# A change to a kernel

A Trainium2 kernel in Tile for eight cores. Each change is traced through the code before it is run; then its result is given, and at the end why.

## The inputs

From the reference program:

~~~python
D_MODEL = 1024
BATCH = 1
SEQ = 256
DEPTH = 1
MOBA_HEADS = 8
MOBA_HEAD_DIM = 64
MOBA_BLOCK = 256
MOBA_TOPK = 3
MOBA_Q_CHUNK = 64
DIFF_HEADS = 4
DIFF_HEAD_DIM = 64
ATTN_Q_BLOCK = 128
ROPE_THETA = 10000.0
N_GROUPS = 4
EXPERTS_PER_GROUP = 8
N_EXPERTS = N_GROUPS * EXPERTS_PER_GROUP
EXPERT_TOPK = 2
D_EXPERT = 512
NORM_EPS = 1e-6
NEG_INF = -1e30
MOBA_WIDTH = MOBA_HEADS * MOBA_HEAD_DIM
DIFF_QK_WIDTH = DIFF_HEADS * 2 * DIFF_HEAD_DIM
DIFF_V_WIDTH = DIFF_HEADS * 2 * DIFF_HEAD_DIM
_SEGMENTS = (MOBA_WIDTH, MOBA_WIDTH, MOBA_WIDTH, DIFF_QK_WIDTH, DIFF_QK_WIDTH, DIFF_V_WIDTH, D_MODEL, D_MODEL)
IN_WIDTH = sum(_SEGMENTS)
IN_SPLITS = tuple(int(s) for s in np.cumsum(_SEGMENTS)[:-1])
kernel_name = 'hybrid_moba_diffattn_hmoe_adaln'
_drawn_inputs = setup_float32
def setup_float32(seed: int = 0) -> dict:
    key = jax.random.key(0)
    ks = jax.random.split(key, 24)
    D = D_MODEL
    def nrm(k, shape, scale):
        return jax.random.normal(k, shape, jnp.float32) * scale
    return {
        'x': nrm(ks[0], (BATCH, SEQ, D), 1.0),
        'c': nrm(ks[1], (BATCH, D), 1.0),
        'w_ada': nrm(ks[2], (DEPTH, D, 6 * D), 0.5 * D ** -0.5),
        'b_ada': nrm(ks[3], (DEPTH, 6 * D), 0.02),
        'norm1_g': 1.0 + nrm(ks[4], (DEPTH, D), 0.02),
        'w_in': nrm(ks[5], (DEPTH, D, IN_WIDTH), D ** -0.5),
        'lambda_q1': nrm(ks[6], (DEPTH, DIFF_HEAD_DIM), 0.1),
        'lambda_k1': nrm(ks[7], (DEPTH, DIFF_HEAD_DIM), 0.1),
        'lambda_q2': nrm(ks[8], (DEPTH, DIFF_HEAD_DIM), 0.1),
        'lambda_k2': nrm(ks[9], (DEPTH, DIFF_HEAD_DIM), 0.1),
        'diff_subln_g': 1.0 + nrm(ks[10], (DEPTH, 2 * DIFF_HEAD_DIM), 0.02),
        'w_proj_moba': nrm(ks[11], (DEPTH, MOBA_WIDTH, D), MOBA_WIDTH ** -0.5),
        'w_proj_diff': nrm(ks[12], (DEPTH, DIFF_V_WIDTH, D), DIFF_V_WIDTH ** -0.5),
        'w_out': nrm(ks[13], (DEPTH, D, D), D ** -0.5),
        'norm2_g': 1.0 + nrm(ks[14], (DEPTH, D), 0.02),
        'w_group': nrm(ks[15], (DEPTH, D, N_GROUPS), D ** -0.5),
        'b_group': nrm(ks[16], (DEPTH, N_GROUPS), 0.01),
        'w_expert': nrm(ks[17], (DEPTH, D, N_EXPERTS), D ** -0.5),
        'b_expert': nrm(ks[18], (DEPTH, N_EXPERTS), 0.01),
        'w_gate': nrm(ks[19], (DEPTH, N_EXPERTS, D, D_EXPERT), D ** -0.5),
        'w_up': nrm(ks[20], (DEPTH, N_EXPERTS, D, D_EXPERT), D ** -0.5),
        'w_down': nrm(ks[21], (DEPTH, N_EXPERTS, D_EXPERT, D), D_EXPERT ** -0.5),
        'final_g': 1.0 + nrm(ks[22], (D,), 0.02),
    }
def setup_float32(seed=0):
    import zlib
    import numpy as np
    out = dict(_drawn_inputs(seed))
    spreads = {}
    factors = {'b_ada': 2.98,
     'norm1_g': 7.835,
     'lambda_q1': 64.0,
     'lambda_k1': 5.392,
     'lambda_q2': 4.232,
     'lambda_k2': 8.0,
     'diff_subln_g': 8.0,
     'norm2_g': 5.443,
     'b_group': 8.0,
     'b_expert': 8.0,
     'final_g': 8.065}
    for name, (base, spread) in spreads.items():
        noise = np.random.default_rng([zlib.crc32(name.encode()), seed]).standard_normal(out[name].shape)
        drawn = base * np.exp(spread * noise) if base else spread * noise
        out[name] = jnp.asarray(drawn.astype(out[name].dtype))
    for name, factor in factors.items():
        out[name] = (out[name] * factor).astype(out[name].dtype)
    return out
def setup_inputs():
    return {k: jnp.asarray(v).astype(jnp.bfloat16) for k, v in setup_float32(0).items()}
~~~

## The kernel

This version passes the check below.

~~~python
import numpy as np
from concourse import mybir, bass
from concourse.masks import make_identity, make_causal_mask, make_upper_triangular
AX = ("core_a", "core_b", "hbm")
GROUPS = [list(range(8))]
f32 = mybir.dt.float32
f16 = mybir.dt.float16
bf = mybir.dt.bfloat16
ALU = mybir.AluOpType
ACTF = mybir.ActivationFunctionType
XAX = mybir.AxisListType.X
def input_shard_spec():
    return {
        "w_ada": (None, AX, None),
        "c": (None, AX),
        "w_gate": (None, AX, None, None),
        "w_up": (None, AX, None, None),
        "w_down": (None, AX, None, None),
    }
def bc(ap, axis, n):
    a = ap.unsqueeze(axis)
    shape = list(a.shape)
    shape[axis] = n
    return a.broadcast_to(shape)
def rope_consts():
    inv = 1.0 / (10000.0 ** (np.arange(0, 64, 2, dtype=np.float32) / 64))
    ang = np.arange(256, dtype=np.float32)[None, :] * inv[:, None].astype(np.float32)
    cos, sin = np.cos(ang), np.sin(ang)
    return np.stack([cos, sin], 1).astype(np.float32)
def kernel(tc, ins, outs):
    nc = tc.nc
    V, A, G, PE, SP = nc.vector, nc.scalar, nc.gpsimd, nc.tensor, nc.sync
    out = outs[0]
    def mm(o, l, r, s, e):
        return nc.tensor.matmul(o, l, r, start=s, stop=e)
    def exchange(pairs, **kw):
        with tc.collective(replica_groups=GROUPS, shared_outs=[d[:] for d, _ in pairs], sems=len(pairs)) as cc:
            incs = [cc.remote_dma_broadcast_einops(d[:], s[:], remote_sem=cc.sems[i], **kw) for i, (d, s) in enumerate(pairs)]
            for i, (d, s) in enumerate(pairs):
                cc.wait_inc(cc.sems[i], incs[i], acquire=[d[:]])
    with tc.sbuf_pool(name="sbo", bufs=1) as sbo, tc.sbuf_pool(name="sb", bufs=1) as sb, tc.psum_pool(name="ps", bufs=1) as ps:
        _n = [0]
        KB = 1024
        CAP = 64
        place = {
            "wp": 0, "xg": 0, "ysp0": 4 * KB, "hidb": 4 * KB, "SwTb": 6 * KB, "ysp4": 6 * KB, "ysp6": 7 * KB, "yrp0": 8 * KB, "yrp4": 10 * KB, "yrp6": 11 * KB, "hid": 12 * KB, "fs": 14 * KB,
            "wo": 16 * KB, "ye0": 16 * KB, "ye1": 18 * KB, "sg": 20 * KB, "fo": 24 * KB, "Sg": 28 * KB, "Sw": 29 * KB, "SwT": 30 * KB,
            "hh": 32 * KB, "hl": 36 * KB, "mg": 32 * KB, "x2": 34 * KB, "h2": 35 * KB, "h2h": 36 * KB, "hs0": 37 * KB, "hs1": 38 * KB,
            "ada": 40 * KB, "weu3": 40 * KB, "H0": 48 * KB, "H1": 50 * KB,
            "xs": 53 * KB, "hf": 53 * KB, "weg3": 53 * KB,
            "wi": 61 * KB, "wed3": 61 * KB,
        }
        def T(shape, dt, name):
            _n[0] += 1
            if name in place:
                return sbo.tile(shape, dt, name=f"{name}_{_n[0]}", tag=f"{name}_{_n[0]}", offset=place[name])
            return sb.tile(shape, dt, name=f"{name}_{_n[0]}", tag=f"{name}_{_n[0]}")
        def P(tag, shape, dt=f32):
            _n[0] += 1
            return ps.tile(shape, dt, name=f"p{tag}_{_n[0]}", tag=tag)
        def after(x, *ys):
            for y in ys:
                tc.add_manual_dep(x.ins, y.ins.name, mybir.DependencyInfo(mybir.DependencyClass.NoSync, mybir.DependencyReason.DATA), reason="order")
        pid = SP.partition_id()
        A.preload_act_table_set("natural_log_exp_and_others")
        eps = T([128, 1], f32, "eps")
        V.memset(eps[:], 1e-6)
        def rsqrt(o, i, scale):
            A.activation(o, i, ACTF.Ln, scale=scale, bias=eps[:])
            A.activation(o, o, ACTF.Exp, scale=-0.5)
        chain = []
        def load(o, i, back=None):
            d = SP.dma_start(out=o, in_=i)
            if back:
                if len(chain) >= back:
                    tc.add_manual_dep(d.ins, chain[-back].ins.name, mybir.DependencyInfo(mybir.DependencyClass.Sync, mybir.DependencyReason.DATA), reason="pace")
                chain.append(d)
            return d
        win = ins["w_in"]
        crow = T([1, 128], bf, "crow")
        load(crow[:], ins["c"][:, :])
        ada = T([128, 6144], bf, "ada")
        load(ada[:, 0:2048], ins["w_ada"][0, :, 0:2048])
        xt = T([128, 2, 1024], bf, "xt")
        load(xt[:], ins["x"][0].rearrange("(a p) d -> p a d", p=128))
        vra = T([24, 128], bf, "vra")
        load(vra[0:16, :], ins["b_ada"][0, 0:2048].rearrange("(r p) -> r p", p=128))
        load(vra[16:24, :], ins["norm1_g"][0].rearrange("(r p) -> r p", p=128))
        ropes = T([32, 2, 256], f32, "ropes")
        load(ropes[:], nc.inline_tensor(rope_consts(), name="rope_tab")[:, :, :])
        wi = T([128, 8, 7, 64], bf, "wi")
        for j0, j1 in ((0, 4), (4, 8)):
            rows = win[0, 128 * j0:128 * j1, :].rearrange("(k p) c -> p k c", p=128)
            for i, sg_ in enumerate((0, 3, 1, 4, 2)):
                load(wi[:, j0:j1, i, :], rows[:, :, bass.ds(pid * 64 + 512 * sg_, 64)])
            load(wi[:, j0:j1, 5:7, :].rearrange("p k a c -> p k (a c)"), rows[:, :, bass.ds((pid // 2) * 128 + 2560, 128)])
        load(ada[:, 2048:4096], ins["w_ada"][0, :, 2048:4096], 3)
        vrb = T([57, 128], bf, "vrb")
        load(vrb[0:32, :], ins["b_ada"][0, 2048:6144].rearrange("(r p) -> r p", p=128))
        load(ada[:, 4096:6144], ins["w_ada"][0, :, 4096:6144], 3)
        load(vrb[32:40, :], ins["norm2_g"][0].rearrange("(r p) -> r p", p=128))
        load(vrb[40:41, :], ins["diff_subln_g"][:, :])
        wgt = T([128, 8, 256], bf, "wgt")
        load(wgt[:], win[0, :, bass.ds(pid * 256 + 3072, 256)].rearrange("(k p) c -> p k c", p=128), 3)
        lams = T([1, 4, 64], bf, "lams")
        xo = T([32, 1024], bf, "xo")
        rb = T([1, 36], bf, "rb")
        wrb = T([128, 8, 36], bf, "wrb")
        fgb = T([128, 2, 128], bf, "fgb")
        small = [(lams[:, i, :], ins[n][:, :]) for i, n in enumerate(("lambda_q1", "lambda_k1", "lambda_q2", "lambda_k2"))]
        small += [(xo[:], ins["x"][0, bass.ds(pid * 32, 32), :]), (rb[:, 0:4], ins["b_group"][:, :]), (rb[:, 4:36], ins["b_expert"][:, :])]
        small += [(wrb[:, :, 0:4], ins["w_group"][0].rearrange("(k p) c -> p k c", p=128)), (wrb[:, :, 4:36], ins["w_expert"][0].rearrange("(k p) c -> p k c", p=128))]
        small += [(fgb[32 * c:32 * c + 32], ins["final_g"][:].rearrange("(h c f) -> c h f", h=2, c=4)[c].partition_broadcast(32)) for c in range(4)]
        wp = T([128, 8, 1024], bf, "wp")
        wo = T([128, 8, 1024], bf, "wo")
        for h in range(16):
            n = ("w_proj_moba", "w_proj_diff", "w_out", "w_out")[h // 4]
            load((wp if h < 8 else wo)[:, h % 8, :], ins[n][0, 128 * (h % (8 if h >= 8 else 4)):128 * (h % (8 if h >= 8 else 4)) + 128], 4)
            if h < len(small):
                load(*small[h])
        weg, weu, wed = [], [], []
        def load_gu(e):
            weg.append(T([128, 8, 512], bf, f"weg{e}"))
            weu.append(T([128, 8, 512], bf, f"weu{e}"))
            for w, n in ((weg, "w_gate"), (weu, "w_up")):
                for h in range(4):
                    load(w[e][:, 2 * h:2 * h + 2, :], ins[n][0, e, 256 * h:256 * h + 256].rearrange("(k p) c -> p k c", p=128), 4)
        def load_down(e0):
            for e in (e0, e0 + 1):
                wed.append(T([128, 4, 1024], bf, f"wed{e}"))
            for h in range(2):
                for k in range(2):
                    for e in (e0, e0 + 1):
                        if e0 and h:
                            c = slice(512 + 256 * k, 768 + 256 * k)
                            load(wed[e][:, :, c], ins["w_down"][0, e, :, c].rearrange("(k p) c -> p k c", p=128), 4)
                        else:
                            load(wed[e][:, 2 * k:2 * k + 2, 512 * h:512 * h + 512], ins["w_down"][0, e, 256 * k:256 * k + 256, 512 * h:512 * h + 512].rearrange("(k p) c -> p k c", p=128), 4)
        load_gu(0)
        load_gu(1)
        load_down(0)
        load_gu(2)
        ident = T([128, 128], f32, "ident")
        make_identity(nc, ident[:])
        identb = T([128, 128], bf, "identb")
        G.tensor_copy(identb[:], ident[:])
        ones = T([128, 128], f32, "ones")
        G.memset(ones[:], 1.0)
        onesb = T([128, 1], bf, "onesb")
        G.memset(onesb[:], 1.0)
        cmask = T([128, 384], bf, "cmask")
        G.memset(cmask[:], 0.0)
        make_causal_mask(nc, cmask[:, 0:128], mask_val=-1e30)
        G.tensor_copy(cmask[:, 256:384], cmask[:, 0:128])
        identh = T([128, 128], f16, "identh")
        G.tensor_copy(identh[:], ident[:])
        ustr = T([128, 128], bf, "ustr")
        make_upper_triangular(nc, ustr[:], val=1.0, diag=False)
        uinc = T([128, 128], bf, "uinc")
        make_upper_triangular(nc, uinc[:], val=1.0, diag=True)
        iota_i = T([128, 64], mybir.dt.int32, "iota_i")
        G.iota(iota_i[:], pattern=[[1, 64]], base=1, channel_multiplier=0)
        iota = T([128, 64], f32, "iota")
        G.tensor_copy(iota[:], iota_i[:])
        qsum = T([128, 4, 32], f32, "qsum")
        V.tensor_reduce(qsum[:, 0, :], ident[:].rearrange("p (i t) -> p t i", i=4), XAX, ALU.add)
        for i in range(1, 4):
            G.tensor_copy(qsum[:, i, :], qsum[:, 0, :])
        perm = T([128, 128], f32, "perm")
        G.tensor_copy(perm[:].rearrange("p (h a c) -> p h a c", h=2, a=2)[:, :, 0, :], ident[:].rearrange("p (h a c) -> p h a c", h=2, a=2)[:, :, 1, :])
        G.tensor_copy(perm[:].rearrange("p (h a c) -> p h a c", h=2, a=2)[:, :, 1, :], ident[:].rearrange("p (h a c) -> p h a c", h=2, a=2)[:, :, 0, :])
        zerob = T([128, 512], bf, "zerob")
        G.memset(zerob[:], 0.0)
        rope = T([128, 2, 256], f32, "rope")
        for g in range(4):
            if g % 2:
                G.tensor_copy(rope[32 * g:32 * g + 32], ropes[:])
            else:
                G.tensor_copy(rope[32 * g:32 * g + 32, 0, :], ropes[:, 0, :])
                G.tensor_scalar(rope[32 * g:32 * g + 32, 1, :], ropes[:, 1, :], -1.0, None, ALU.mult)
        pcc = P("a", [128, 1], bf)
        nc.tensor.transpose(pcc[:], crow[:], identb[0:1, 0:1])
        cc_ = T([128, 1], f32, "cc_")
        V.tensor_copy(cc_[:], pcc[:])
        cc_ = cc_[:]
        ce = T([128, 1], f32, "ce")
        cexp = A.activation(ce[:], cc_, ACTF.Exp, scale=-1.0)
        V.tensor_scalar(ce[:], ce[:], 1.0, None, ALU.add)
        V.reciprocal(ce[:], ce[:])
        V.tensor_tensor(ce[:], ce[:], cc_, ALU.mult)
        chl = T([128, 2], f16, "chl")
        V.tensor_copy(chl[:, 0:1], ce[:])
        chl_done = V.tensor_tensor(chl[:, 1:2], ce[:], chl[:, 0:1], ALU.subtract)
        pwm = P("d", [128, 512])
        def warm(n, *prev):
            w = None
            for i in range(n):
                w2 = mm(pwm[:, 0:128], identb[:], identb[:], True, True)
                if w is None and prev:
                    after(w2, *prev)
                w = w2
            return w
        w1 = warm(14)
        def mods_part(c0, n, tag):
            pm = P(tag, [128, n, 2])
            for j in range(n):
                last = mm(pm[:, j, :], ada[:, 128 * (c0 + j):128 * (c0 + j) + 128], chl[:], True, True)
            s = T([128, n], f32, "mods")
            red = V.tensor_reduce(s[:], pm[:], XAX, ALU.add)
            g = T([128, 8, n], f32, "modg")
            exchange([(g, s)], repeat="R P F -> S P R F")
            return g, last, red
        def mods_sum(g, n, bias):
            m = T([128, n], f32, "modm")
            V.tensor_reduce(m[:], g[:].rearrange("p r c -> p c r"), XAX, ALU.add)
            V.tensor_tensor(m[:], m[:], bias, ALU.add)
            return m
        mg1, ml1, mr1 = mods_part(0, 16, "b")
        w2 = warm(40, ml1)
        pva = P("c", [128, 24], bf)
        after(nc.tensor.transpose(pva[:], vra[:], identb[0:24, 0:24]), w2)
        vca = T([128, 24], f32, "vca")
        vcopy = V.tensor_copy(vca[:], pva[:])
        ssq = T([128, 2], f32, "ssq")
        xs = T([128, 2, 1024], f32, "xs")
        xsT = [P(t, [128, 2, 256]) for t in "efgh"]
        after(A.activation(xs[:, 0, :], xt[:, 0, :], ACTF.Square, accum_out=ssq[:, 0:1]), cexp)
        after(V.scalar_tensor_tensor(xs[:, 1, :], xt[:, 1, :], 1.0, xt[:, 1, :], ALU.mult, ALU.mult, accum_out=ssq[:, 1:2]), mr1)
        r1 = T([128, 2], f32, "r1")
        rsqrt(r1[:], ssq[:], 1.0 / 1024)
        A.activation(xs[:, 0, :], xt[:, 0, :], ACTF.Copy, scale=r1[:, 0:1])
        after(vcopy, V.tensor_scalar(xs[:, 1, :], xt[:, 1, :], r1[:, 1:2], None, ALU.mult))
        for j in range(8):
            for a in range(2):
                nc.tensor.transpose(xsT[j // 2][:, j % 2, 128 * a:128 * a + 128], xs[:, a, 128 * j:128 * j + 128], ident[:])
        m1 = mods_sum(mg1, 16, vca[:, 0:16])
        sh1 = m1[:, 0:8]
        A1 = T([128, 8], f32, "A1")
        V.scalar_tensor_tensor(A1[:], m1[:, 8:16], 1.0, vca[:, 16:24], ALU.add, ALU.mult)
        hh = T([128, 8, 256], f16, "hh")
        hl = T([128, 8, 256], f16, "hl")
        hf = T([128, 8, 256], f32, "hf")
        QA, KA, V0, V1 = P("a", [128, 256]), P("b", [128, 256]), P("c", [128, 192]), P("d", [128, 192])
        for j in range(8):
            src = xsT[j // 2][:, j % 2, :]
            A.activation(hf[:, j, :], src, ACTF.Identity, bias=sh1[:, j:j + 1], scale=A1[:, j:j + 1])
            V.tensor_copy(hh[:, j, :], hf[:, j, :])
            (G if j % 3 == 2 else V).tensor_tensor(hl[:, j, :], hf[:, j, :], hh[:, j, :], ALU.subtract)
            for i, hx in enumerate((hh, hl)):
                s, e = (j == 0 and i == 0), (j == 7 and i == 1)
                mm(QA[:], wi[:, j, 0:2, :].rearrange("p a c -> p (a c)"), hx[:, j, :], s, e)
                mm(KA[:], wi[:, j, 2:4, :].rearrange("p a c -> p (a c)"), hx[:, j, :], s, e)
                wv = wi[:, j, 4:7, :].rearrange("p a c -> p (a c)")
                mm(V0[:], hx[:, j, 0:128], wv, s, e)
                qkv = mm(V1[:], hx[:, j, 128:256], wv, s, e)
        pg = [P("e", [128, 256]), None]
        def gates(j, ks, prev):
            for k in ks:
                for i, hx in enumerate((hh, hl)):
                    last = mm(pg[j][:], wgt[:, k, 128 * j:128 * j + 128], hx[:, k, :], k == 0 and i == 0, k == 7 and i == 1)
                    if k == ks[0] and i == 0:
                        after(last, prev)
            return last
        Q, K, Qs, Ks, tq, tk = [T([128, 256], f32, n) for n in ("Q", "K", "Qs", "Ks", "tq", "tk")]
        prot = P("g", [128, 2, 256])
        A.copy(Qs[:], QA[:])
        A.copy(Ks[:], KA[:])
        mm(prot[:, 0, :], perm[:], Qs[:], True, True)
        lastrot = mm(prot[:, 1, :], perm[:], Ks[:], True, True)
        V.tensor_tensor(Q[:], QA[:], rope[:, 0, :], ALU.mult)
        V.tensor_tensor(K[:], KA[:], rope[:, 0, :], ALU.mult)
        V.tensor_tensor(tq[:], prot[:, 0, :], rope[:, 1, :], ALU.mult)
        V.tensor_tensor(tk[:], prot[:, 1, :], rope[:, 1, :], ALU.mult)
        V.tensor_tensor(Q[:], Q[:], tq[:], ALU.add)
        V.tensor_tensor(K[:], K[:], tk[:], ALU.add)
        gates(0, range(8), lastrot)
        vs = [T([128, 256], f32, "vs") for _ in range(2)]
        for a, v in ((0, V0), (1, V1)):
            A.copy(vs[a][:, 0:64], v[:, 0:64])
            A.copy(vs[a][:, 64:256], v[:, 0:192])
        oT = []
        S_ = [P("a", [128, 384]), P("b", [128, 384])]
        for h in range(2):
            mm(S_[h][:], identb[:], cmask[:], True, False)
        for h in range(2):
            b0 = 64 * h
            S = S_[h]
            mm(S[:, 0:128], Q[b0:b0 + 64, 0:128], K[b0:b0 + 64, 0:128], False, False)
            smm = mm(S[:, 128:384], Q[b0:b0 + 64, 128:256], K[b0:b0 + 64, :], False, True)
        pvb = P("c", [128, 41], bf)
        after(nc.tensor.transpose(pvb[:], vrb[0:41, :], identb[0:41, 0:41]), smm)
        vcb = T([128, 41], f32, "vcb")
        V.tensor_copy(vcb[:], pvb[:])
        mg2, ml2, _ = mods_part(16, 32, "d")
        pg[1] = P("f", [128, 256])
        gates(1, range(5), ml2)
        PT_ = [P("c", [128, 384]), P("d", [128, 384])]
        for h in range(2):
            S = S_[h]
            mx = T([128, 2], f32, "mx")
            V.tensor_reduce(mx[:, 0:1], S[:, 0:128], XAX, ALU.max)
            V.tensor_reduce(mx[:, 1:2], S[:, 128:384], XAX, ALU.max)
            V.tensor_scalar(mx[:], mx[:], -0.125, None, ALU.mult)
            pr = T([128, 384], f32, "pr")
            sm = T([128, 2], f32, "sm")
            A.activation(pr[:, 0:128], S[:, 0:128], ACTF.Exp, bias=mx[:, 0:1], scale=0.125, accum_out=sm[:, 0:1])
            A.activation(pr[:, 128:384], S[:, 128:384], ACTF.Exp, bias=mx[:, 1:2], scale=0.125, accum_out=sm[:, 1:2])
            V.reciprocal(sm[:], sm[:])
            dg = T([128, 2, 128], f32, "dg")
            for a in range(2):
                dgl = V.tensor_scalar(dg[:, a, :], ident[:], sm[:, a:a + 1], None, ALU.mult)
            PT = PT_[h]
            for i in range(3):
                mm(PT[:, 128 * i:128 * i + 128], pr[:, 128 * i:128 * i + 128], dg[:, min(i, 1), :], True, True)
            pt = T([128, 384], f32, "pt")
            ptl = (A.copy if h else V.tensor_copy)(pt[:], PT[:])
            O = P("ab"[h], [128, 256])
            vsl = slice(128 * h, 128 * h + 128)
            mm(O[:, 0:128], vs[0][:, vsl], pt[:, 0:128], True, True)
            mm(O[:, 128:256], vs[0][:, vsl], pt[:, 128:256], True, False)
            oml = mm(O[:, 128:256], vs[1][:, vsl], pt[:, 256:384], False, True)
            o = T([128, 8, 32], f32, "o")
            ocp = A.copy(o[:], O[:].rearrange("p (s t) -> p s t", s=8))
            oT.append(o)
        load_gu(3)
        load_down(2)
        gates(1, range(5, 8), oml)
        m2 = mods_sum(mg2, 32, vcb[:, 0:32])
        g1, sh2, sc2, g2 = [m2[:, 8 * i:8 * i + 8] for i in range(4)]
        A2 = T([128, 8], f32, "A2")
        V.scalar_tensor_tensor(A2[:], sc2, 1.0, vcb[:, 32:40], ALU.add, ALU.mult)
        wr = T([128, 8, 36], f32, "wr")
        G.tensor_copy(wr[:], wrb[:])
        rb32 = T([1, 36], f32, "rb32")
        G.tensor_copy(rb32[:], rb[:])
        sh2b = T([128, 8, 32], f32, "sh2b")
        V.tensor_copy(sh2b[:], bc(sh2, 2, 32))
        pbias = P("e", [32, 36])
        mm(pbias[:], ones[0:1, 0:32], rb32[:], True, False)
        for j in range(8):
            mm(pbias[:], sh2b[:, j, :], wr[:, j, :], False, j == 7)
        biasr = T([32, 36], f32, "biasr")
        V.tensor_copy(biasr[:], pbias[:])
        gs = T([128, 8, 2, 32], f32, "gs")
        for j in range(2):
            A.activation(gs[:, :, j, :], pg[j][:].rearrange("p (s t) -> p s t", s=8), ACTF.Exp, scale=-1.0)
            V.tensor_scalar(gs[:, :, j, :], gs[:, :, j, :], 1e18, 1.0, ALU.min, ALU.add)
            A.activation(gs[:, :, j, :], gs[:, :, j, :], ACTF.Ln)
            A.activation(gs[:, :, j, :], gs[:, :, j, :], ACTF.Exp, scale=-1.0)
        gr = T([128, 8, 2, 32], f32, "gr")
        om = T([128, 8, 32], f32, "om")
        od = T([128, 8, 32], f32, "od")
        with tc.collective(replica_groups=GROUPS, shared_outs=[om[:], od[:], gr[:]], sems=3) as cx:
            i0 = cx.remote_dma_broadcast_einops(om[:], oT[0][:], remote_sem=cx.sems[0], rearrange="R P S F -> S P R F")
            i1 = cx.remote_dma_broadcast_einops(od[:], oT[1][:], remote_sem=cx.sems[1], rearrange="R P S F -> S P R F")
            i2 = cx.remote_dma_broadcast_einops(gr[:], gs[:], remote_sem=cx.sems[2], rearrange="R P S J F -> S P R J F")
            cx.wait_inc(cx.sems[0], i0, acquire=[om[:]])
            cx.wait_inc(cx.sems[1], i1, acquire=[od[:]])
            cx.wait_inc(cx.sems[2], i2, acquire=[gr[:]])
        lp = T([1, 2, 64], f32, "lp")
        after(V.tensor_tensor(lp[:], lams[:, 0::2, :], lams[:, 1::2, :], ALU.mult), ptl)
        l2 = T([1, 2], f32, "l2")
        V.tensor_reduce(l2[:], lp[:], XAX, ALU.add)
        A.activation(l2[:], l2[:], ACTF.Exp)
        nlam = T([1, 1], f32, "nlam")
        V.tensor_tensor(nlam[:], l2[:, 1:2], l2[:, 0:1], ALU.subtract)
        V.tensor_scalar(nlam[:], nlam[:], -0.2, None, ALU.add)
        pl = P("c", [128, 1])
        mm(pl[:], ones[0:1, :], nlam[:], True, True)
        nl = T([128, 1], f32, "nl")
        V.tensor_copy(nl[:], pl[:])
        sub8 = T([128, 1], f32, "sub8")
        G.tensor_scalar(sub8[:], vcb[:, 40:41], 0.8, None, ALU.mult)
        zero = T([128, 128], f16, "zero")
        G.memset(zero[:], 0.0)
        pxo = P("g", [128, 8, 32], bf)
        for j in range(8):
            after(nc.tensor.transpose(pxo[:, j, :], xo[:, 128 * j:128 * j + 128], identb[0:32, 0:32]), oml)
        xT = T([128, 8, 32], f32, "xT")
        after(A.copy(xT[:], pxo[:]), ocp)
        hi = T([128, 8, 32], f16, "hi")
        lo = T([128, 8, 32], f16, "lo")
        for b, r in ((0, 0), (64, 1)):
            src = om[b:b + 64, r::2, :]
            A.copy(hi[b:b + 64, 0:4, :], src)
            lom = V.tensor_tensor(lo[b:b + 64, 0:4, :], src, hi[b:b + 64, 0:4, :], ALU.subtract)
        dd = T([128, 4, 32], f32, "dd")
        V.scalar_tensor_tensor(dd[:], od[:, 1::2, :], nl[:], od[:, 0::2, :], ALU.mult, ALU.add)
        sq = T([128, 4, 32], f32, "sq")
        V.tensor_tensor(sq[:], dd[:], dd[:], ALU.mult)
        pq = P("b", [128, 128])
        mm(pq[:], ones[:], sq[:].rearrange("p a t -> p (a t)"), True, True)
        rs = T([128, 4, 32], f32, "rs")
        rsqrt(rs[:].rearrange("p a t -> p (a t)"), pq[:], 1.0 / 128)
        V.scalar_tensor_tensor(dd[:], dd[:], sub8[:], rs[:], ALU.mult, ALU.mult)
        A.copy(hi[:, 4:8, :], dd[:])
        V.tensor_tensor(lo[:, 4:8, :], dd[:], hi[:, 4:8, :], ALU.subtract)
        pp = [P("d", [128, 2, 4, 32]), P("c", [128, 2, 4, 32])]
        for br in range(2):
            for h in range(2):
                for c in range(4):
                    cb = 4 * h + c
                    for k in range(4):
                        for i, hx in enumerate((hi, lo)):
                            mm(pp[h][:, br, c, :], wp[:, 4 * br + k, 128 * cb:128 * cb + 128], hx[:, 4 * br + k, :], k == 0 and i == 0, k == 3 and i == 1)
        grv = gr[:].rearrange("p r j t -> p (r j) t").rearrange("p (b c) t -> p b c t", b=2)
        mg = T([128, 2, 8, 32], f32, "mg")
        mh = T([128, 8, 32], f16, "mh")
        ml = T([128, 8, 32], f16, "ml")
        for h in range(2):
            c = slice(4 * h, 4 * h + 4)
            for br in range(2):
                V.tensor_tensor(mg[:, br, c, :], pp[h][:, br], grv[:, br, c, :], ALU.mult)
            V.tensor_tensor(mg[:, 0, c, :], mg[:, 0, c, :], mg[:, 1, c, :], ALU.add)
            A.copy(mh[:, c, :], mg[:, 0, c, :])
            V.tensor_tensor(ml[:, c, :], mg[:, 0, c, :], mh[:, c, :], ALU.subtract)
        pz = [P("a", [128, 4, 32]), P("b", [128, 4, 32])]
        for zh in range(2):
            mm(pz[zh][:].rearrange("p c t -> p (c t)"), zero[:], identh[:], True, False)
        for kh in range(2):
            for zh in range(2):
                for c in range(4):
                    cb = 4 * zh + c
                    for k in range(4 * kh, 4 * kh + 4):
                        for i, hx in enumerate((mh, ml)):
                            mm(pz[zh][:, c, :], wo[:, k, 128 * cb:128 * cb + 128], hx[:, k, :], False, kh == 1 and c == 3 and k == 7 and i == 1)
        x2 = T([128, 8, 32], f32, "x2")
        XA = T([128, 8, 32], f32, "XA")
        XAh = T([128, 8, 32], f16, "h2h")
        s2 = T([128, 8, 32], f32, "s2")
        p2 = P("d", [32, 1])
        pr_ = P("c", [32, 36])
        for zh in range(2):
            c = slice(4 * zh, 4 * zh + 4)
            V.tensor_tensor(x2[:, c], pz[zh][:], bc(g1[:, c], 2, 32), ALU.mult)
            V.tensor_tensor(x2[:, c], x2[:, c], xT[:, c], ALU.add)
            A.activation(s2[:, c], x2[:, c], ACTF.Square)
            V.tensor_tensor(XA[:, c], x2[:, c], bc(A2[:, c], 2, 32), ALU.mult)
            A.copy(XAh[:, c], XA[:, c])
            for j in range(4 * zh, 4 * zh + 4):
                mm(pr_[:], XA[:, j, :], wr[:, j, :], j == 0, j == 7)
            for j in range(4 * zh, 4 * zh + 4):
                lastp2 = mm(p2[:], s2[:, j, :], ones[:, 0:1], j == 0, j == 7)
        r2 = T([32, 1], f32, "r2")
        A.activation(r2[:], p2[:], ACTF.Ln, scale=1.0 / 1024, bias=eps[0:32])
        A.activation(r2[:], r2[:], ACTF.Exp, scale=-0.5)
        pn = P("e", [32, 1024], f16)
        for j in range(8):
            lastpn = nc.tensor.transpose(pn[:, 128 * j:128 * j + 128], XAh[:, j, :], identh[:])
            if j == 0:
                after(lastpn, lastp2)
        px2 = P("f", [128, 2, 128])
        for h in range(2):
            wx = mm(px2[:, h, :], x2[:, 4 * h:4 * h + 4, :].rearrange("p c t -> p (c t)"), ident[:], True, True)
            after(wx, lastpn)
        pwm3 = P("d", [128, 512])
        for i in range(68):
            after(mm(pwm3[:, 0:128], identb[:], identb[:], True, True), wx)
        x2n = T([128, 2, 128], f32, "x2n")
        hs = [T([32, 512], f16, f"hs{i}") for i in range(2)]
        ws = T([32, 32], f16, "ws")
        lg = T([32, 36], f32, "lg")
        V.scalar_tensor_tensor(lg[:], pr_[:], r2[:], biasr[:], ALU.mult, ALU.add)
        ngm = T([32, 1], f32, "ngm")
        V.tensor_reduce(ngm[:], lg[:, 0:4], XAX, ALU.max, negate=True)
        gx = T([32, 4], f32, "gx")
        gsum = T([32, 1], f32, "gsum")
        A.activation(gx[:], lg[:, 0:4], ACTF.Exp, bias=ngm[:], accum_out=gsum[:])
        pen = T([32, 4], f32, "pen")
        V.tensor_scalar(pen[:], lg[:, 0:4], ngm[:], 0.0, ALU.add, ALU.is_lt)
        em = T([32, 32], f32, "em")
        V.scalar_tensor_tensor(em[:].rearrange("t (g e) -> t g e", g=4), bc(pen[:], 2, 8), -1e30, lg[:, 4:36].rearrange("t (g e) -> t g e", g=4), ALU.mult, ALU.add)
        m8 = T([32, 8], f32, "m8")
        V.max(m8[:], em[:])
        nm1 = T([32, 1], f32, "nm1")
        V.tensor_scalar(nm1[:], m8[:, 0:1], -1.0, None, ALU.mult)
        A.activation(hs[0][:], pn[:, 0:512], ACTF.Copy, scale=r2[:])
        ex = T([32, 32], f32, "ex")
        exi = A.activation(ex[:], em[:], ACTF.Exp, bias=nm1[:])
        after(A.activation(hs[1][:], pn[:, 512:1024], ACTF.Copy, scale=r2[:]), exi)
        esum = T([32, 1], f32, "esum")
        V.scalar_tensor_tensor(ex[:], em[:], m8[:, 1:2], ex[:], ALU.is_ge, ALU.mult, accum_out=esum[:])
        V.tensor_tensor(esum[:], esum[:], gsum[:], ALU.mult)
        V.reciprocal(esum[:], esum[:])
        V.tensor_scalar(ws[:], ex[:], esum[:], None, ALU.mult)
        after(A.copy(x2n[:], px2[:]), exi)
        H = [T([128, 2, 512], f16, f"H{i}") for i in range(2)]
        Wa = T([128, 2, 32], f16, "Wa")
        exchange([(H[0], hs[0]), (Wa, ws), (H[1], hs[1])], repeat="R t f -> S (R t) f", strict_dest=False)
        vpid = V.partition_id()
        mk = T([128, 2, 4], bf, "mk")
        wsel = Wa[:, :, bass.ds(vpid * 4, 4)]
        V.tensor_scalar(mk[:], wsel, 0.0, None, ALU.is_gt)
        pc = P("g", [128, 2, 4])
        mm(pc[:, 0, :], ustr[:], mk[:, 0, :], True, False)
        mm(pc[:, 0, :], ustr[:], mk[:, 1, :], False, True)
        mm(pc[:, 1, :], uinc[:], mk[:, 0, :], True, False)
        mm(pc[:, 1, :], ustr[:], mk[:, 1, :], False, True)
        ps1 = T([128, 2, 4], f32, "ps1")
        V.scalar_tensor_tensor(ps1[:], pc[:], 1.0, mk[:], ALU.add, ALU.mult)
        ptot = P("h", [1, 4])
        for a in range(2):
            mm(ptot[:], onesb[:], mk[:, a, :], a == 0, a == 1)
        Sg = T([128, 2, 4, 64], f16, "Sg")
        for a in range(2):
            sgl = V.tensor_tensor(Sg[:, a], bc(iota[:], 1, 4), bc(ps1[:, a, :], 2, 64), ALU.is_equal)
        Wm = T([128, 2, 4], f32, "Wm")
        after(V.tensor_copy(Wm[:], wsel), sgl)
        most = T([1, 1], mybir.dt.int32, "most")
        xg = T([128, 8, 256], bf, "xg")
        def gather():
            for q in range(4):
                px = P("cdab"[q], [128, 2, 256])
                for j in range(2):
                    for a in range(2):
                        mm(px[:, j, :], H[q // 2][:, a, 128 * (2 * (q % 2) + j):128 * (2 * (q % 2) + j) + 128], Sg[:, a].rearrange("p e c -> p (e c)"), a == 0, a == 1)
                for j in range(2):
                    b = 2 * q + j
                    if q % 2:
                        A.activation(xg[:, b, :], px[:, j, :], ACTF.Identity, bias=sh2[:, b:b + 1])
                    else:
                        V.tensor_scalar(xg[:, b, :], px[:, j, :], sh2[:, b:b + 1], None, ALU.add)
        def spread(dst):
            for pr2 in range(2):
                pw = P("cd"[pr2], [128, 2, 128], bf)
                for a in range(2):
                    nc.tensor.transpose(pw[:, a, :], Sw[:, a, 2 * pr2:2 * pr2 + 2, :].rearrange("p e c -> p (e c)"), identb[:])
                A.copy(dst[:, pr2, :].rearrange("q (p a) -> q a p", a=2), pw[:])
        gather()
        V.tensor_reduce(most[:], ptot[:], XAX, ALU.max)
        Sw = T([128, 2, 4, 64], bf, "Sw")
        G.tensor_tensor(Sw[:], Sg[:], bc(Wm[:], 3, 64), ALU.mult)
        SwT = T([128, 2, 256], bf, "SwT")
        spread(SwT)
        ye = [T([128, 1024], bf, f"ye{i}") for i in range(2)]
        hid = T([128, 4, 4, 64], bf, "hid")
        sg = T([128, 4, 4, 64], f32, "sg")
        yT = [P(t, [128, 2, 256]) for t in "efgh"]
        parts = [(0, 4), (4, 6), (6, 8)]
        ys = [T([128, b1 - b0, 8, 32], bf, f"ysp{b0}") for b0, b1 in parts]
        yr = [T([128, 8, b1 - b0, 32], bf, f"yrp{b0}") for b0, b1 in parts]
        for z in range(4):
            mm(yT[z][:].rearrange("p j t -> p (j t)"), zerob[:, 0:128], zerob[:], True, False)
        def gate_up(e, hid, main=True):
            pgu = P("ab"[e % 2], [128, 2, 4, 64])
            for w, i in ((weg, 0), (weu, 1)):
                for f in range(4):
                    for k in range(8):
                        last = mm(pgu[:, i, f, :], w[e][:, k, 128 * f:128 * f + 128], xg[:, k, 64 * e:64 * e + 64], k == 0, k == 7)
            if main:
                silu = A.activation(sg[:, e], pgu[:, 0], ACTF.Silu)
            else:
                silu = A.activation(sg[:, e], pgu[:, 0], ACTF.Exp, scale=-1.0)
                V.tensor_scalar(sg[:, e], sg[:, e], 1.0, None, ALU.add)
                V.reciprocal(sg[:, e], sg[:, e])
                V.tensor_tensor(sg[:, e], sg[:, e], pgu[:, 0], ALU.mult)
            V.tensor_tensor(hid[:, e], sg[:, e], pgu[:, 1], ALU.mult)
            return last, silu
        def down(pr2, c0, c1, tag, hid, prev=None):
            py = P(tag, [128, c1 - c0])
            e = 2 * pr2
            for k in range(4):
                for q in range(2):
                    last = nc.tensor.matmul(py[64 * q:64 * q + 64, :], hid[:, e + q, k, :], wed[e + q][:, k, c0:c1], start=k == 0, stop=k == 3, tile_position=(0, 64 * q))
                    if prev is not None and k == 0:
                        after(last, prev)
            (V.tensor_copy if tag == "c" else A.copy)(ye[pr2][:, c0:c1], py[:])
            return last
        def combine(pr2, b0, b1, prev, SwT, main=True):
            for j in range(b0, b1):
                last = mm(yT[j // 2][:, j % 2, :], ye[pr2][:, 128 * j:128 * j + 128], SwT[:, pr2, :], False, main and pr2 == 1 and j % 2 == 1)
                if j == b0:
                    after(last, prev)
            return last
        gate_up(0, hid)
        gl, _ = gate_up(1, hid)
        dl = down(0, 0, 512, "c", hid, gl)
        down(0, 512, 1024, "d", hid, dl)
        g2l, _ = gate_up(2, hid)
        combine(0, 0, 8, g2l, SwT)
        gl, silu = gate_up(3, hid)
        after(A.preload_act_table_set("natural_log_exp_and_others"), silu)
        cnt = nc.values_load(most[0:1, 0:1], engines=(mybir.EngineType.PE, mybir.EngineType.Activation, mybir.EngineType.DVE), min_val=0, max_val=256)
        def more(r):
            psr = T([128, 2, 4], f32, "psr")
            V.tensor_scalar(psr[:], ps1[:], -float(CAP * r), None, ALU.add)
            for a in range(2):
                V.tensor_tensor(Sg[:, a], bc(iota[:], 1, 4), bc(psr[:, a, :], 2, 64), ALU.is_equal)
            gather()
            V.tensor_tensor(Sw[:], Sg[:], bc(Wm[:], 3, 64), ALU.mult)
            spread(SwTb)
            for e in range(4):
                gate_up(e, hidb, False)
            for pr2 in range(2):
                down(pr2, 0, 512, "c", hidb)
                dl = down(pr2, 512, 1024, "d", hidb)
                combine(pr2, 0, 8, dl, SwTb, False)
            if CAP * (r + 1) < 256:
                with tc.If(cnt > CAP * (r + 1)):
                    more(r + 1)
        hidb = T([128, 4, 4, 64], bf, "hidb")
        SwTb = T([128, 2, 256], bf, "SwTb")
        with tc.If(cnt > CAP):
            more(1)
        dl = down(1, 0, 512, "c", hid)
        dl = down(1, 512, 768, "d", hid, dl)
        dl = combine(1, 0, 4, dl, SwT)
        dl = down(1, 768, 1024, "a", hid, dl)
        dl = combine(1, 4, 6, dl, SwT)
        lastc = combine(1, 6, 8, dl, SwT)
        for p, (b0, b1) in enumerate(parts):
            for j in range(b0, b1):
                gj = g2[:, j:j + 1]
                src = yT[j // 2][:, j % 2, :].rearrange("p (s t) -> p s t", s=8)
                if (j // 2 if j < 4 else j) % 2:
                    A.activation(ys[p][:, j - b0], src, ACTF.Copy, scale=gj)
                else:
                    V.tensor_scalar(ys[p][:, j - b0], src, gj, None, ALU.mult)
        with tc.collective(replica_groups=GROUPS, shared_outs=[y[:] for y in yr], sems=3) as cy:
            inc = [cy.remote_dma_broadcast_einops(yr[i][:], ys[i][:], remote_sem=cy.sems[i], rearrange="R P J S F -> S P R J F") for i in range(3)]
            for i in range(3):
                cy.wait_inc(cy.sems[i], inc[i], acquire=[yr[i][:]])
        pf = [P("b", [128, 128]), P("c", [128, 128])]
        for half in range(2):
            pfl = mm(pf[half][:], ident[:], x2n[:, half, :], True, False)
            after(pfl, lastc)
        pwm2 = P("a", [128, 512])
        for i in range(4):
            after(mm(pwm2[:, 0:128], identb[:], identb[:], True, True), pfl)
        for r in range(8):
            mm(pf[0][:], yr[0][:, r].rearrange("p j t -> p (j t)"), identb[:], False, r == 7)
        for p in (1, 2):
            for r in range(8):
                hp = slice(64 * p - 64, 64 * p)
                nc.tensor.matmul(pf[1][hp, :], yr[p][:, r].rearrange("p j t -> p (j t)"), identb[:], start=False, stop=r == 7, tile_position=(0, 64 * p - 64))
        ssq3 = T([128, 2], f32, "ssq3")
        junk = T([128, 128], f32, "junk")
        xg3 = T([128, 2, 128], f32, "xg3")
        p3 = P("d", [128, 1])
        for half in range(2):
            A.activation(junk[:], pf[half][:], ACTF.Square, accum_out=ssq3[:, half:half + 1])
            mm(p3[:], qsum[:].rearrange("p i t -> p (i t)"), ssq3[:, half:half + 1], half == 0, half == 1)
            V.tensor_tensor(xg3[:, half, :], pf[half][:], fgb[:, half, :], ALU.mult)
        r3 = T([128, 1], f32, "r3")
        rsqrt(r3[:], p3[:], 1.0 / 1024)
        fs = [T([128, 128], bf, "fsa"), T([128, 128], bf, "fsb")]
        V.tensor_scalar(fs[0][:], xg3[:, 0, :], r3[:], None, ALU.mult)
        A.activation(fs[1][:], xg3[:, 1, :], ACTF.Copy, scale=r3[:])
        fo = [T([128, 2, 256], bf, f"fo{i}") for i in range(4)]
        with tc.collective(replica_groups=GROUPS, shared_outs=[f[:] for f in fo], sems=4) as cz:
            tot = [0] * 4
            for h in range(2):
                for c in range(4):
                    i = 2 * h + c // 2
                    tot[i] += cz.remote_dma_broadcast_einops(fo[i][:, :, 128 * (c % 2):128 * (c % 2) + 128], fs[h][32 * c:32 * c + 32, :], remote_sem=cz.sems[i], repeat="R t f -> S (R t) f", strict_dest=False)
            for i in range(4):
                cz.wait_inc(cz.sems[i], tot[i], acquire=[fo[i][:]])
        for i in range(4):
            (A if i % 2 else SP).dma_start(out=out[0].rearrange("(p a) d -> p a d", a=2)[:, :, 256 * i:256 * i + 256], in_=fo[i][:])
~~~

## The check

Each version is built for the chip and then run in the instruction-level simulator with its race detector on. The run must end, and the outputs must be finite and agree with the reference within bounds. A version can fail by a data race, a semaphore race, a deadlock, NaN or inf, wrong values, a read of memory that it has not written, or a refusal by the build. The simulator fills memory that was never written with NaN and refuses most reads of bytes that still belong to an earlier tile. Tile gives a tile its slot at its first write; tiles of one tag take their slots in the order in which the code first writes them, while other ready work may be reordered; a deadlock over slots is found when the kernel is built.

## Change 1, to the kernel above

~~~diff
--- before.py
+++ after.py
@@ -41,9 +41,9 @@
     with tc.sbuf_pool(name="sbo", bufs=1) as sbo, tc.sbuf_pool(name="sb", bufs=1) as sb, tc.psum_pool(name="ps", bufs=1) as ps:
         _n = [0]
         KB = 1024
-        CAP = 64
+        CAP, TOP = 64, 256
         place = {
-            "wp": 0, "xg": 0, "ysp0": 4 * KB, "hidb": 4 * KB, "SwTb": 6 * KB, "ysp4": 6 * KB, "ysp6": 7 * KB, "yrp0": 8 * KB, "yrp4": 10 * KB, "yrp6": 11 * KB, "hid": 12 * KB, "fs": 14 * KB,
+            "wp": 0, "xg": 0, "ysp0": 4 * KB,  "ysp4": 6 * KB, "ysp6": 7 * KB, "yrp0": 8 * KB, "yrp4": 10 * KB, "yrp6": 11 * KB, "hid": 12 * KB, "fs": 14 * KB,
             "wo": 16 * KB, "ye0": 16 * KB, "ye1": 18 * KB, "sg": 20 * KB, "fo": 24 * KB, "Sg": 28 * KB, "Sw": 29 * KB, "SwT": 30 * KB,
             "hh": 32 * KB, "hl": 36 * KB, "mg": 32 * KB, "x2": 34 * KB, "h2": 35 * KB, "h2h": 36 * KB, "hs0": 37 * KB, "hs1": 38 * KB,
             "ada": 40 * KB, "weu3": 40 * KB, "H0": 48 * KB, "H1": 50 * KB,
@@ -498,15 +498,11 @@
         mm(pc[:, 1, :], ustr[:], mk[:, 1, :], False, True)
         ps1 = T([128, 2, 4], f32, "ps1")
         V.scalar_tensor_tensor(ps1[:], pc[:], 1.0, mk[:], ALU.add, ALU.mult)
-        ptot = P("h", [1, 4])
-        for a in range(2):
-            mm(ptot[:], onesb[:], mk[:, a, :], a == 0, a == 1)
         Sg = T([128, 2, 4, 64], f16, "Sg")
         for a in range(2):
             sgl = V.tensor_tensor(Sg[:, a], bc(iota[:], 1, 4), bc(ps1[:, a, :], 2, 64), ALU.is_equal)
         Wm = T([128, 2, 4], f32, "Wm")
         after(V.tensor_copy(Wm[:], wsel), sgl)
-        most = T([1, 1], mybir.dt.int32, "most")
         xg = T([128, 8, 256], bf, "xg")
         def gather():
             for q in range(4):
@@ -527,7 +523,6 @@
                     nc.tensor.transpose(pw[:, a, :], Sw[:, a, 2 * pr2:2 * pr2 + 2, :].rearrange("p e c -> p (e c)"), identb[:])
                 A.copy(dst[:, pr2, :].rearrange("q (p a) -> q a p", a=2), pw[:])
         gather()
-        V.tensor_reduce(most[:], ptot[:], XAX, ALU.max)
         Sw = T([128, 2, 4, 64], bf, "Sw")
         G.tensor_tensor(Sw[:], Sg[:], bc(Wm[:], 3, 64), ALU.mult)
         SwT = T([128, 2, 256], bf, "SwT")
@@ -554,8 +549,8 @@
                 V.tensor_scalar(sg[:, e], sg[:, e], 1.0, None, ALU.add)
                 V.reciprocal(sg[:, e], sg[:, e])
                 V.tensor_tensor(sg[:, e], sg[:, e], pgu[:, 0], ALU.mult)
-            V.tensor_tensor(hid[:, e], sg[:, e], pgu[:, 1], ALU.mult)
-            return last, silu
+            hm = V.tensor_tensor(hid[:, e], sg[:, e], pgu[:, 1], ALU.mult)
+            return last, silu, hm
         def down(pr2, c0, c1, tag, hid, prev=None):
             py = P(tag, [128, c1 - c0])
             e = 2 * pr2
@@ -573,87 +568,94 @@
                     after(last, prev)
             return last
         gate_up(0, hid)
-        gl, _ = gate_up(1, hid)
+        gl, _, _ = gate_up(1, hid)
         dl = down(0, 0, 512, "c", hid, gl)
         down(0, 512, 1024, "d", hid, dl)
-        g2l, _ = gate_up(2, hid)
+        g2l, _, _ = gate_up(2, hid)
         combine(0, 0, 8, g2l, SwT)
-        gl, silu = gate_up(3, hid)
+        gl, silu, h3 = gate_up(3, hid)
         after(A.preload_act_table_set("natural_log_exp_and_others"), silu)
-        cnt = nc.values_load(most[0:1, 0:1], engines=(mybir.EngineType.PE, mybir.EngineType.Activation, mybir.EngineType.DVE), min_val=0, max_val=256)
-        def more(r):
-            psr = T([128, 2, 4], f32, "psr")
-            V.tensor_scalar(psr[:], ps1[:], -float(CAP * r), None, ALU.add)
-            for a in range(2):
-                V.tensor_tensor(Sg[:, a], bc(iota[:], 1, 4), bc(psr[:, a, :], 2, 64), ALU.is_equal)
-            gather()
-            V.tensor_tensor(Sw[:], Sg[:], bc(Wm[:], 3, 64), ALU.mult)
-            spread(SwTb)
-            for e in range(4):
-                gate_up(e, hidb, False)
-            for pr2 in range(2):
-                down(pr2, 0, 512, "c", hidb)
-                dl = down(pr2, 512, 1024, "d", hidb)
-                combine(pr2, 0, 8, dl, SwTb, False)
-            if CAP * (r + 1) < 256:
-                with tc.If(cnt > CAP * (r + 1)):
-                    more(r + 1)
-        hidb = T([128, 4, 4, 64], bf, "hidb")
-        SwTb = T([128, 2, 256], bf, "SwTb")
-        with tc.If(cnt > CAP):
-            more(1)
+        mka = T([128, 2, 32], bf, "mka")
+        after(V.tensor_scalar(mka[:], Wa[:], 0.0, None, ALU.is_gt), h3)
+        ptot = P("a", [1, 32])
+        for a in range(2):
+            after(mm(ptot[:], onesb[:], mka[:, a, :], a == 0, a == 1), gl)
+        most = T([1, 1], mybir.dt.int32, "most")
+        V.tensor_reduce(most[:], ptot[:], XAX, ALU.max)
         dl = down(1, 0, 512, "c", hid)
         dl = down(1, 512, 768, "d", hid, dl)
         dl = combine(1, 0, 4, dl, SwT)
         dl = down(1, 768, 1024, "a", hid, dl)
         dl = combine(1, 4, 6, dl, SwT)
         lastc = combine(1, 6, 8, dl, SwT)
-        for p, (b0, b1) in enumerate(parts):
-            for j in range(b0, b1):
-                gj = g2[:, j:j + 1]
-                src = yT[j // 2][:, j % 2, :].rearrange("p (s t) -> p s t", s=8)
-                if (j // 2 if j < 4 else j) % 2:
-                    A.activation(ys[p][:, j - b0], src, ACTF.Copy, scale=gj)
-                else:
-                    V.tensor_scalar(ys[p][:, j - b0], src, gj, None, ALU.mult)
-        with tc.collective(replica_groups=GROUPS, shared_outs=[y[:] for y in yr], sems=3) as cy:
-            inc = [cy.remote_dma_broadcast_einops(yr[i][:], ys[i][:], remote_sem=cy.sems[i], rearrange="R P J S F -> S P R J F") for i in range(3)]
-            for i in range(3):
-                cy.wait_inc(cy.sems[i], inc[i], acquire=[yr[i][:]])
-        pf = [P("b", [128, 128]), P("c", [128, 128])]
-        for half in range(2):
-            pfl = mm(pf[half][:], ident[:], x2n[:, half, :], True, False)
-            after(pfl, lastc)
-        pwm2 = P("a", [128, 512])
-        for i in range(4):
-            after(mm(pwm2[:, 0:128], identb[:], identb[:], True, True), pfl)
-        for r in range(8):
-            mm(pf[0][:], yr[0][:, r].rearrange("p j t -> p (j t)"), identb[:], False, r == 7)
-        for p in (1, 2):
-            for r in range(8):
-                hp = slice(64 * p - 64, 64 * p)
-                nc.tensor.matmul(pf[1][hp, :], yr[p][:, r].rearrange("p j t -> p (j t)"), identb[:], start=False, stop=r == 7, tile_position=(0, 64 * p - 64))
         ssq3 = T([128, 2], f32, "ssq3")
         junk = T([128, 128], f32, "junk")
         xg3 = T([128, 2, 128], f32, "xg3")
-        p3 = P("d", [128, 1])
-        for half in range(2):
-            A.activation(junk[:], pf[half][:], ACTF.Square, accum_out=ssq3[:, half:half + 1])
-            mm(p3[:], qsum[:].rearrange("p i t -> p (i t)"), ssq3[:, half:half + 1], half == 0, half == 1)
-            V.tensor_tensor(xg3[:, half, :], pf[half][:], fgb[:, half, :], ALU.mult)
         r3 = T([128, 1], f32, "r3")
-        rsqrt(r3[:], p3[:], 1.0 / 1024)
         fs = [T([128, 128], bf, "fsa"), T([128, 128], bf, "fsb")]
-        V.tensor_scalar(fs[0][:], xg3[:, 0, :], r3[:], None, ALU.mult)
-        A.activation(fs[1][:], xg3[:, 1, :], ACTF.Copy, scale=r3[:])
         fo = [T([128, 2, 256], bf, f"fo{i}") for i in range(4)]
-        with tc.collective(replica_groups=GROUPS, shared_outs=[f[:] for f in fo], sems=4) as cz:
-            tot = [0] * 4
-            for h in range(2):
-                for c in range(4):
-                    i = 2 * h + c // 2
-                    tot[i] += cz.remote_dma_broadcast_einops(fo[i][:, :, 128 * (c % 2):128 * (c % 2) + 128], fs[h][32 * c:32 * c + 32, :], remote_sem=cz.sems[i], repeat="R t f -> S (R t) f", strict_dest=False)
+        def tail(lastc):
+            for p, (b0, b1) in enumerate(parts):
+                for j in range(b0, b1):
+                    gj = g2[:, j:j + 1]
+                    src = yT[j // 2][:, j % 2, :].rearrange("p (s t) -> p s t", s=8)
+                    if (j // 2 if j < 4 else j) % 2:
+                        A.activation(ys[p][:, j - b0], src, ACTF.Copy, scale=gj)
+                    else:
+                        V.tensor_scalar(ys[p][:, j - b0], src, gj, None, ALU.mult)
+            with tc.collective(replica_groups=GROUPS, shared_outs=[y[:] for y in yr], sems=3) as cy:
+                inc = [cy.remote_dma_broadcast_einops(yr[i][:], ys[i][:], remote_sem=cy.sems[i], rearrange="R P J S F -> S P R J F") for i in range(3)]
+                for i in range(3):
+                    cy.wait_inc(cy.sems[i], inc[i], acquire=[yr[i][:]])
+            pf = [P("b", [128, 128]), P("c", [128, 128])]
+            for half in range(2):
+                pfl = mm(pf[half][:], ident[:], x2n[:, half, :], True, False)
+                after(pfl, lastc)
+            for r in range(8):
+                mm(pf[0][:], yr[0][:, r].rearrange("p j t -> p (j t)"), identb[:], False, r == 7)
+            for p in (1, 2):
+                for r in range(8):
+                    hp = slice(64 * p - 64, 64 * p)
+                    nc.tensor.matmul(pf[1][hp, :], yr[p][:, r].rearrange("p j t -> p (j t)"), identb[:], start=False, stop=r == 7, tile_position=(0, 64 * p - 64))
+            p3 = P("d", [128, 1])
+            for half in range(2):
+                A.activation(junk[:], pf[half][:], ACTF.Square, accum_out=ssq3[:, half:half + 1])
+                mm(p3[:], qsum[:].rearrange("p i t -> p (i t)"), ssq3[:, half:half + 1], half == 0, half == 1)
+                V.tensor_tensor(xg3[:, half, :], pf[half][:], fgb[:, half, :], ALU.mult)
+            rsqrt(r3[:], p3[:], 1.0 / 1024)
+            V.tensor_scalar(fs[0][:], xg3[:, 0, :], r3[:], None, ALU.mult)
+            A.activation(fs[1][:], xg3[:, 1, :], ACTF.Copy, scale=r3[:])
+            with tc.collective(replica_groups=GROUPS, shared_outs=[f[:] for f in fo], sems=4) as cz:
+                tot = [0] * 4
+                for h in range(2):
+                    for c in range(4):
+                        i = 2 * h + c // 2
+                        tot[i] += cz.remote_dma_broadcast_einops(fo[i][:, :, 128 * (c % 2):128 * (c % 2) + 128], fs[h][32 * c:32 * c + 32, :], remote_sem=cz.sems[i], repeat="R t f -> S (R t) f", strict_dest=False)
+                for i in range(4):
+                    cz.wait_inc(cz.sems[i], tot[i], acquire=[fo[i][:]])
             for i in range(4):
-                cz.wait_inc(cz.sems[i], tot[i], acquire=[fo[i][:]])
-        for i in range(4):
-            (A if i % 2 else SP).dma_start(out=out[0].rearrange("(p a) d -> p a d", a=2)[:, :, 256 * i:256 * i + 256], in_=fo[i][:])
+                (A if i % 2 else SP).dma_start(out=out[0].rearrange("(p a) d -> p a d", a=2)[:, :, 256 * i:256 * i + 256], in_=fo[i][:])
+            return pf
+        pf = tail(lastc)
+        cnt = nc.values_load(most[0:1, 0:1], min_val=0, max_val=256)
+        psr = T([128, 2, 4], f32, "psr")
+        with tc.If(cnt > CAP):
+            for half in range(2):
+                V.tensor_copy(x2n[:, half, :], pf[half][:])
+            for z in range(4):
+                mm(yT[z][:].rearrange("p j t -> p (j t)"), zerob[:, 0:128], zerob[:], True, False)
+            V.tensor_copy(psr[:], ps1[:])
+            for r in range(CAP, TOP, CAP):
+                V.tensor_scalar(psr[:], psr[:], -float(CAP), None, ALU.add)
+                for a in range(2):
+                    V.tensor_tensor(Sg[:, a], bc(iota[:], 1, 4), bc(psr[:, a, :], 2, 64), ALU.is_equal)
+                gather()
+                V.tensor_tensor(Sw[:], Sg[:], bc(Wm[:], 3, 64), ALU.mult)
+                spread(SwT)
+                for e in range(4):
+                    gate_up(e, hid, False)
+                for pr2 in range(2):
+                    down(pr2, 0, 512, "c", hid)
+                    dl = down(pr2, 512, 1024, "d", hid)
+                    lastc = combine(pr2, 0, 8, dl, SwT, r + CAP == TOP)
+            tail(lastc)
~~~

### Trace

1. Hunks in order.
   - `CAP, TOP = 64, 256`. `hidb` and `SwTb` leave `place`.
   - The early `ptot` (tag "h"), `most`, and the early `tensor_reduce` into `most` are removed.
   - `gate_up` returns a third value, `hm`, the multiply that writes `hid[:, e]`.
   - The early `values_load`, the recursive `more` and its `tc.If` go. New tiles: `mka` [128,2,32] bf16, `ptot` [1,32] on tag "a", `most` after it.
   - The finish moves into `tail(lastc)` (PSUM tags b, c, d; collectives `cy` with 3 sems and `cz` with 4; output DMAs). `pwm2` on tag "a" is dropped. `tail` runs once unconditionally.
   - `cnt` is loaded on default engines after it. A `tc.If(cnt > CAP)` copies `pf` to `x2n`, zeroes `yT`, loops three rounds and calls `tail` again.

2. `place` without `hidb` and `SwTb`. Does any name still use them? `more` is gone, and the If uses `hid` (12-14 KB) and `SwT` (30-31 KB). No dangling name remains. New unplaced space is `mka`, 128 bytes per partition, and one `psr` of 32 bytes instead of three. Growth is small, so no sum is needed.

3. Overlays for the late reuse. The If rereads `H0` (48-50 KB) and `H1` (50-52 KB). It rewrites `xg` (0-4), `Sg` (28-29), `Sw` (29-30), `SwT` (30-31), `sg` (20-24), `ye0`/`ye1` (16-20) and `hid` (12-14). The tiles first written by the first `tail` or its peers are `ysp0` (4-6), `ysp4` (6-7), `ysp6` (7-8), `yrp0` (8-10), `yrp4` (10-11) and `yrp6` (11-12). `weu3` covers 40-48, `weg3` 53-61, `wed3` 61-69. All are disjoint. `fo0` to `fo3` and `fsa`, `fsb` do not match the keys "fo" and "fs", so they come from `sb`. No stale-tile read arises here.

4. `mka` and `ptot`. `V.tensor_scalar(mka[:], Wa[:], 0.0, None, ALU.is_gt)` reads all of `Wa` [128,2,32], filled by the exchange before `wsel` was read. `mm(ptot[:], onesb[:], mka[:, a, :], ...)` has stationary [128,1], moving [128,32] and output [1,32], 128 bytes in one bank; a=0 starts, a=1 stops. bf16 holds 0 and 1 exactly, and the fp32 sum reaches at most 256. VectorE may read PSUM and write int32 to SBUF. The operands are legal and the count exact.

5. Tag "a" order: `gate_up(0)`, `gate_up(2)`, `ptot`, `down(1, 768, 1024, "a")`. Can the manual edges close a cycle? `mka` follows `h3`, and `h3` needs gate_up(3)'s matmuls, which use tag "b". `ptot` needs the slot of gate_up(2), freed by its `hid` multiply, plus `mka` and `gl`. `most` reads `ptot`; then `down(..."a")` takes the slot. Nothing before `ptot` in that chain waits on a later user. There is no cycle.

6. Removing the early `ptot` from tag "h": `xsT[3]` is followed directly by `yT[3]`. `yT` on e-h is zeroed, accumulated, and read by `tail`. The tag sequence only loses a member. The removed `pwm2` had no reader; its matmuls only filled time. pf[0] on "b" follows gate_up(3), pf[1] on "c" follows `down(1,0,512,"c")`, p3 on "d" follows `down(1,512,768,"d")`; each predecessor has its consumers printed earlier.

7. First `tail` against the old body: the same statements in the same order, minus `pwm2`. The hoisted tiles (`ssq3`, `junk`, `xg3`, `r3`, `fs`, `fo`) get their first writes inside `tail` before any read. `lastc` is passed in as the parameter. `ssq3` is rewritten only by the second call. The unconditional path yields the same values for counts up to 64.

8. Do all cores branch alike? Formerly each core tested its own four experts, which would be fatal around a collective. Now `most` is the maximum over all 32 columns of `Wa`, and every core receives the same broadcast. So all eight take the same side, and a peer is not left waiting.

9. Is the branch taken with these inputs? 256 tokens times 2 choices over 32 experts average 16 per expert. Token-dependent logits are scaled by `norm2_g` of about 5.4, well above the common shift from `sh2` and the biases of about 0.08. A maximum above 64 looks unlikely, though it cannot be computed on paper.

10. Arithmetic of the branch. `psr` starts as `ps1` and loses 64 per trip. r=64 selects ranks 65-128 as 1-64, r=128 selects 129-192, r=192 selects 193-256; unselected zeros go negative and never match `iota`. `yT` is cleared by a start=True matmul, and the last `combine` stops at r+CAP = 256. `x2n` takes `pf`, residual plus first pass, and the second `tail` adds only the remainder. Nothing is counted twice.

11. PSUM slots in the branch. `V.tensor_copy(x2n[:, half, :], pf[half][:])` reads tiles allocated outside the If, then `gather` asks for "c", "d", "a", "b" inside. Could the release of `pf` fall after the If and block `gather`? The release depends on all accessors, and the last is that copy, ahead of `gather` in the same body. Where the builder puts a release for a tile opened outside is not shown. This is a residual build risk, not a demonstrated cycle.

12. Collectives in the branch. The second `cy` and `cz` reuse `yr` and `fo`, listed as `shared_outs`, and wait with `acquire` on each tile under their own `sems` handles. Their first-round readers, the `pf` matmuls and output DMAs, are earlier accessors of the same tiles. Seven more handles are small against the 256 semaphores per NeuronCore that the Trainium skill's "Kernel Development and Optimization" page gives, of which some are reserved. The collective's ready handling is not printed, so no verdict rests on it.

13. `values_load` with default engines. `most` is SBUF int32 written by the VectorE reduce. GpSimd and SP now read it too, and SBUF carries no bar like the PSUM one. Since `tail` in the branch issues DMAs and collectives, engines beyond PE, ACT and DVE need the register, so the wider default fits. The sequencers' cost does not affect values.

14. Scalar engine tables: the branch uses Exp, Identity, Copy, Ln and Square, not Silu, because `gate_up(..., False)` takes the Exp route. The preload after `silu` still precedes `tail`'s Ln and Exp. This closes.

15. Weighing: no certain fault on the unconditional path. The main uncertainty is at build, from `pf` crossing into the If and from collectives inside it. The riskiest new access is that `pf` read; it is closed by its place ahead of `gather` in program order. For the cross-core danger, the closing line is the reduction over all 32 columns of `mka`. The forecast is a pass.

Verdict before the run: it passes the check (chance of passing: 70 in 100).

### Result

The version deadlocked.

~~~text
concourse.bass_interp.DeadlockException: Deadlock detected!
Tile pc_217_1713 (needed by I-1714, InstMatmult from kernel.py::35) is waiting for a slot of tag 'c' of pool 'ps' (bufs=1); all of that tag's slots are held by pc_214_1631.
Tile pb_220_1734 (needed by I-1735, InstMatmult from kernel.py::35) is waiting for a slot of tag 'b' of pool 'ps' (bufs=1); all of that tag's slots are held by pb_213_1630.
If the tiles on a line above must be live at the same time, raise bufs= for their tag or give some of them another tag.
Core 0, ins I-1715, InstMatmult from kernel.py::35 deadlocked waiting for instruction I-1714, InstMatmult from kernel.py::35 to start in instruction I-1715
Core 0, ins I-1716, InstMatmult from kernel.py::35 deadlocked waiting for instruction I-1715, InstMatmult from kernel.py::35 to start in instruction I-1716
Core 0, ins I-1718, InstTensorScalarPtr from kernel.py::518 deadlocked waiting for instruction I-1715, InstMatmult from kernel.py::35 to complete in instruction I-1718
Core 0, ins I-1718, InstTensorScalarPtr from kernel.py::518 deadlocked waiting for instruction I-1717, InstMatmult from kernel.py::35 to complete in instruction I-1718
Core 0, ins I-1719, InstTensorScalarPtr from kernel.py::518 deadlocked waiting for instruction I-1718, InstTensorScalarPtr from kernel.py::518 to start in instruction I-1719
Core 0, ins I-1737, InstMatmult from kernel.py::35 deadlocked waiting for instruction I-1736
~~~

## Trying a fix

Step 11 raised this fault as a build risk. The message confirms it: pb_213_1630 and pc_214_1631 are the two `pf` tiles, opened outside the If and still held inside it, while `gather` asks for pc_217_1713 and pb_220_1734. The copies into `x2n` must therefore end `pf`'s last use before the If.

~~~diff
--- before.py
+++ after.py
@@ -640,7 +640,7 @@
         cnt = nc.values_load(most[0:1, 0:1], min_val=0, max_val=256)
         psr = T([128, 2, 4], f32, "psr")
+        for half in range(2):
+            V.tensor_copy(x2n[:, half, :], pf[half][:])
         with tc.If(cnt > CAP):
-            for half in range(2):
-                V.tensor_copy(x2n[:, half, :], pf[half][:])
             for z in range(4):
                 mm(yT[z][:].rearrange("p j t -> p (j t)"), zerob[:, 0:128], zerob[:], True, False)
~~~

Both `pf` tiles now have all their accesses ahead of the If, so tags "b" and "c" are free when `gather` asks for them. Tags "a" and "d" are already finished there, and "e" to "h" only reuse `yT`. The unconditional copies change no output when the branch is skipped. The remaining risk, which the deadlock may have hidden, is the second pair of collectives inside the If and their ordering against the first pair. Chance of passing: 80 in 100.

The patched version passed the check.

The run confirms that moving the copies ahead of the If removes the deadlock for the check; it does not show whether a core took the branch, so the second pass and its collectives may be unexercised, and the patched version was not run on a chip. The price is two copies on every run. "Must" is too strong: accumulating on in `yT`, uncleared, might also avoid the read, untested.

## Why change 1 failed

A tile's slot is released only after all its accessors, and Tile schedules an If as one discrete unit. A PSUM tile first written before an If and read inside it therefore keeps its slot while the body is ordered, and with `bufs=1` a new tile of the same tag in that body cannot start. The original was protected because the one PSUM tile set that its branch used from outside was `yT`, on tags that the branch never requested anew.

On a chip. The build stops while the instructions are being ordered, so no program exists and nothing reaches a chip.

The trace in hindsight. Step 11 quoted the right line and asked the right question, then settled on "the last is that copy, ahead of `gather` in the same body". That took program order inside the body as enough for a release inside the body. The step itself called this a residual build risk, and step 15 then declared it closed by the same order.

Step 12's "Seven more handles" recounts correctly as 3 + 4. Its worry about collectives did not appear in the message, and the patched version keeps them in the branch and passes the check. Step 9's estimate, that a count above 64 looks unlikely, had no bearing on the deadlock, since the build stops whichever way the branch would go.

To carry over. When a conditional block starts to read a PSUM tile first written before it, check whether the same block also asks for a new tile of that tile's tag; with one slot per tag, program order inside the block does not free it, so move the read ahead of the block, or keep the two tiles on different tags or in more slots where PSUM has room.
